# A change to a kernel

A Trainium2 kernel in raw Bass. Each change is traced through the code before it is run; then its result is given, and at the end why.

## The inputs

From the reference program:

~~~python
D_MODEL = 1024
BATCH = 1
SEQ = 512
DEPTH = 2
GRID_W = 64
CTX_LEN = 256
N_MIXERS = 2
N_GLA_LAYERS = (DEPTH + 1) // 2
N_MLA_LAYERS = DEPTH // 2
EPS = 1e-6
GLA_HEADS = 4
GLA_DK = D_MODEL // 2 // GLA_HEADS
GLA_DV = D_MODEL // GLA_HEADS
GLA_GATE_RANK = 16
GLA_GATE_NORMALIZER = 16.0
GLA_CHUNK = 64
GLA_IN = 2 * GLA_HEADS * GLA_DK + 2 * GLA_HEADS * GLA_DV
MLA_HEADS = 8
MLA_NOPE = 128
MLA_ROPE = 64
MLA_QK = MLA_NOPE + MLA_ROPE
MLA_V = 128
MLA_Q_RANK = 384
MLA_KV_RANK = 256
MLA_DOWN = MLA_Q_RANK + MLA_KV_RANK + MLA_ROPE
ROPE_THETA = 10000.0
ROPE_FREQS = MLA_ROPE // 4
Q_BLOCK = 128
D_FF = 2816
CONV_W = 3
HEAD_DIM = 64
SWA_Q_HEADS = 8
SWA_KV_HEADS = 2
WINDOW = 128
BLOCK = 128
DIFF_HEADS = 4
DIFF_QK_DIM = 64
DIFF_V_DIM = 2 * DIFF_QK_DIM
D_FF_2 = ((8 * D_MODEL // 3 + 127) // 128) * 128
CONV_WIDTH = 3
NEG = -1e30
SWA_Q = SWA_Q_HEADS * HEAD_DIM
SWA_KV = SWA_KV_HEADS * HEAD_DIM
DIFF_Q = DIFF_HEADS * 2 * DIFF_QK_DIM
DIFF_V = DIFF_HEADS * DIFF_V_DIM
def setup_inputs(seed=0):
    out = dict(first_inputs(seed))
    for name, value in second_inputs(seed + 1).items():
        if name != "x":
            out[name + "_2"] = value
    return out
def setup_inputs(seed=0):
    import zlib
    import numpy as np
    out = dict(_drawn_inputs(seed))
    spreads = {}
    factors = {'gla_gate_b': 4.126,
     'gla_out_norm': 4.358,
     'mla_q_lora_norm': 8.0,
     'mla_kv_lora_norm': 3.168,
     'mla_q_norm': 8.0,
     'mla_k_norm': 8.0,
     'ffn_conv_b': 3.029,
     'qn_a_2': 8.0,
     'kn_a_2': 8.0,
     'sink_2': 8.0,
     'qn_b_2': 5.516,
     'kn_b_2': 5.922,
     'lk2_2': 4.175,
     'subln_2': 3.916,
     'g_ffn_2': 3.25,
     'conv_b_2': 4.673}
    for name, (base, spread) in spreads.items():
        noise = np.random.default_rng([zlib.crc32(name.encode()), seed]).standard_normal(out[name].shape)
        drawn = base * np.exp(spread * noise) if base else spread * noise
        out[name] = __import__('jax').numpy.asarray(drawn.astype(out[name].dtype))
    for name, factor in factors.items():
        out[name] = (out[name] * factor).astype(out[name].dtype)
    return out
~~~

## The kernel

This version passes the check below. Parts that the changes do not touch are left out, as marked.

~~~python
from contextlib import ExitStack
import numpy as np
import concourse.bass as bass
from concourse import mybir
F32 = mybir.dt.float32
F32R = mybir.dt.float32r
I32 = mybir.dt.int32
ALU = mybir.AluOpType
ACT = mybir.ActivationFunctionType
AX = mybir.AxisListType
P = 128
D = 1024
DT = D // P
NX, NC_ = 512, 256
NT = NX + NC_
SEG_X, SEG_C = (0, NX), (NX, NT)
ALL, ONLY_X = (SEG_X, SEG_C), (SEG_X,)
WIDE = NT + 2
SHIFTED, SHIFTED_X = ((0, WIDE),), ((0, NX + 2),)
# ... lines 20 to 27 left out
NTT = NT // P
LIFT = 20
SLOT = FH * P
ARENA = 32768
RING = 3 * SLOT
# ... lines 33 to 40 stand in the diff
C_ID, C_ONE, C_BLK, C_LAM, C_SEL, C_FIX = 0, 128, 256, 384, 390, 392
PC_COS, PC_SIN, PC_MASK = 128, 640, 1152
# ... lines 43 to 77 left out
    return np.concatenate([fix, gla, axial, plain], axis=1).astype(np.float32)
def wait(eng, point):
    if point is not None:
        eng.wait_ge(*point)
class Counts:
    def __init__(self, sems):
        self.sems, self.n, self.passed = sems, {k: 0 for k in sems}, []
    def at(self, name, lag=0, on=None):
        v = self.n[name] - lag
        return (self.sems[on or name], v) if v > 0 else None
    def next(self, name, by=1):
        self.n[name] += by
        return self.at(name)
    def out(self, name, by=1):
        self.n[name] += by
        self.passed = [*self.passed[-1:], self.at(name)]
        return self.sems[name], by
    def before_last(self):
        return self.passed[0] if len(self.passed) == 2 else None
def columns(w, c, n=P):
    return w[:, c:c + n]
# ... lines 99 to 109 left out
def ffn_tiles(up, down):
    out = []
    for half in range(2):
        for i in range(FH):
            out += [(8, P, lambda g, c=part * FF + (half * FH + i) * P: columns(up(g), c)) for part in range(2)]
        out += [(FH, P, lambda g, r=half * FH * P, c=m * P: columns(down(g)[r:r + FH * P], c)) for m in range(8)]
# ... lines 116 to 129 stand in the diff
        t += [(8, P, lambda g, l=l, c=j * 64: paired(two(g["w_in_2"][l], c, c + 256), 32)) for j in range(4)]
        t += [(8, P, lambda g, l=l, m=m: second_columns(g["w_in_2"][l], m)) for m in range(4, 18)]
        for part in range(2):
# ... lines 133 to 138 stand in the diff
        return ADA_FIRST + b
    return 48 + n // 3 if n % 3 == 0 else 64 + n - n // 3 - 1
def paired_rows(w):
    return np.concatenate([w[a + 64 * j:a + 64 * j + 64] for j in range(4) for a in (0, 256)] + [w[512:]], axis=0)
# ... lines 143 to 176 left out
    return np.concatenate([v, v], axis=1)
# ... lines 178 to 183 left out
    return np.concatenate([v, np.zeros_like(v)], axis=1)
# ... lines 185 to 196 left out
def mla_specs(QN0, QR0, MK0, MV0):
    s = [dict(kind="norm", latent="q", k=3, dmas=2, segs=ONLY_X, half=True, dim=64, gain="qn_rope",
              dst=QR0 + j * NX, rope=QR0 + j * NX) for j in range(4)]
    s += [dict(kind="norm", latent="q", k=3, dmas=1, segs=ONLY_X, half=False, dim=P, gain="qn_nope",
# ... lines 201 to 207 stand in the diff
        return dict(kind="norm", k=8, dmas=dmas, segs=ONLY_X, half=True, dim=64, gain=gain, dst=dst, rope=dst)
    def turned(dst, pitch):
        return dict(kind="turn", k=8, dmas=1, segs=ONLY_X, dst=dst, pitch=pitch)
# ... lines 211 to 216 left out
def build(nc, A, out):
    ctx = ExitStack()
    with ctx:
# ... lines 220 to 226 left out
        WL = sb("w_lo", [P, RING], F32R)
        WH = sb("w_hi", [P, RING], F32R)
        X = sb("X", [P, DT, NT])
        T = sb("temps", [P, 6, NT])
        SQSUM = sb("square_sum", [P, NT])
        CF = sb("fixed_constants", [P, C_FIX])
# ... lines 233 to 251 left out
        START = [0]
# ... lines 253 to 264 left out
        PS = ctx.enter_context(nc.psum_tensor("psum", [P, 8, 512], F32))
# ... lines 266 to 271 left out
        def flat(q):
            return PSF[:, q * 1024:q * 1024 + NT]
# ... lines 274 to 281 left out
        def lin_at(t, segs, slots, upper=0):
            if segs in (SHIFTED, SHIFTED_X) and slots == 4:
                return raw_tile(ALL if segs is SHIFTED else ONLY_X, t - FFN_T[segs is SHIFTED_X])
            if segs is SHIFTED or segs is SHIFTED_X:
                a = t % slots * 1024 + (128 if segs is SHIFTED else 256)
                return PSF[:, a:a + segs[0][1]]
# ... lines 288 to 294 stand in the diff
        def w_hi(t):
            return WH[:, PLACE[t]:PLACE[t] + ROWS[t] * P]
        def w_lo(t):
            return WL[:, PLACE[t]:PLACE[t] + ROWS[t] * P]
        def f_(start, size):
            return AF[:, start:start + size]
        def r_(start, size):
            return AR[:, start:start + size]
# ... lines 303 to 318 left out
        V0, W0, QK0, R0, W2_0, Z1_0 = 18432, 0, 12288, 24576, 30720, 31744
# ... lines 320 to 352 left out
        CN0, LC0, QN0, QR0, MK0, MV0, KPE0, PT0 = 3072, 18560, 12288, 10240, 16384, 22528, 28672, 29440
# ... lines 354 to 358 left out
        SCALED = [ADA_IN[:, 0:NX], ADA_IN[:, NX:2 * NX]]
        QA0, KA0, VA0, QB0, KB0, VB0, PT2, E2 = 8192, 10240, 10752, 11264, 13312, 15360, 17408, 19456
        names = """setup_dma x_in0 x_in1 x_in2 x_in3 x_in4 x_in5 x_in6 x_in7 pc_dma w_in0 w_in1 w_in2 w_in3 w_in4 w_in5 ada_in0 ada_in1 ada_in2 ada_in3 ada_in4 ada_in5 ada_in6 ada_in7 rows_in rows_silu block_in0 block_in1 block_in2 block_in3 late_in0 late_in1 out_dma w2_dma
            vt_in ready act_own dve_own w_hi w_lo lin_done free_a free_v
# ... lines 363 to 369 stand in the diff
        def conv_col(kind, l, tap, part, half, i):
            if kind == 1:
# ... lines 372 to 388 left out
        def decay(h, kind):
# ... lines 390 to 395 stand in the diff
            return QK0 + (h + 4 * v) * NT
        def ffn_sum(t):
            return pair((t + (2 if t == FFN_T[0] else 0)) % 4)
# ... lines 399 to 408 left out
        LATENTS = ((3, NX, LC0, 384, CNQ0), (2, NT, LC0 + 3 * NX, 256, CN0), (1, NT, LC0 + 3 * NX + 2 * NT, 64, None))
        E1 = [T[:, 2 + n, :] for n in range(4)]
        KV_ROOT, KPE_ROOT, KPE_SQ = (f_(a, NT) for a in (6144, 9216, 8448))
        KV_BUFS = [X[:, 3 * t:3 * t + 3, NX:NT] for t in range(2)]
        def thirds(ap):
# ... lines 414 to 425 stand in the diff
        PTB = AF[:, PT2:PT2 + 2048].rearrange("p (t q) -> p t q", q=NX)
# ... lines 427 to 435 left out
        def _(sp):
            C = Counts(sems)
            def load(t):
                if FREED[t] > 0:
                    sp.wait_ge(sems["lin_done"], FREED[t])
                src = weights[START[t]:START[t + 1]].rearrange("(p n) -> p n", p=P)
                sp.dma_start(raw(t), src).then_inc(*C.out(f"w_in{t % N_IN}", 16))
# ... lines 443 to 460 left out
            sp.dma_start(f_(C_ROWS[0], 2048), A["c_rows"]).then_inc(*C.out("rows_in", 16))
# ... lines 462 to 466 left out
            for t in range(4, N_TILES):
# ... lines 468 to 471 left out
                if t == FFN_T[0] + 3:
                    sp.dma_start(f_(C_ROWS[1], 2048), A["c_rows"]).then_inc(*C.out("rows_in", 16))
# ... lines 474 to 476 left out
                if t == FFN_T[1]:
                    sp.wait_ge(sems["rope_made"], MLA_ROPES)
# ... lines 479 to 485 left out
        def _(pool):
            C = Counts(sems)
            pool.dma_start(CF[:, :], const[:, 0:C_FIX]).then_inc(*C.out("setup_dma", 16))
            def swap_rows(to, dst, landed):
                for row in range(2):
                    pool.dma_start(to[row:P:2, :], AF[1 - row:P:2, dst:dst + NX]).then_inc(*C.out(landed, 16))
            def swap(dst, made, turned):
                pool.wait_ge(sems["tail_made"], made)
                if turned >= 2:
                    pool.wait_ge(sems["rope_made"], turned)
                swap_rows(ROTATED[turned % 2], dst, f"rot_in{turned % 2}")
            pool.wait_ge(sems["lin_done"], FFN_T[0] + 2)
# ... lines 498 to 501 left out
            pool.wait_ge(sems["kpe_made"], 1)
            swap_rows(KPE_TURNED, KPE0, "kpe_in")
            specs = mla_specs(QN0, QR0, MK0, MV0)
            for n in range(4):
                swap(specs[n]["rope"], n + 1, n)
            specs = second_specs(QA0, KA0, VA0, QB0, KB0, VB0)
# ... lines 508 to 514 left out
        def _(pe):
            C = Counts(sems)
            ident, ones, blk = CF[:, C_ID:C_ID + P], CF[:, C_ONE:C_ONE + P], CF[:, C_BLK:C_BLK + P]
            mm = pe.matmul
            def linear(n, segs, hi, lo, free, slots, ready=None, between=None, upper=0, inside=None, freed=None):
                tiles = range(C.n["lin_done"], C.n["lin_done"] + n)
                for t in tiles:
                    if inside is None:
                        pe.wait_ge(sems["w_lo"], t + 1)
                    wait(pe, C.at(free, lag=slots - 1) if freed is None else freed or None)
                    C.n[free] += 1
                n_k = ROWS[tiles[0]]
                for k in range(n_k):
# ... lines 528 to 530 left out
                    for t in tiles:
                        if inside is not None and k == 0:
                            pe.wait_ge(sems["w_lo"], t + 1)
# ... lines 534 to 537 left out
                        if k == n_k - 1:
                            last.then_inc(*C.out("lin_done"))
# ... lines 540 to 547 left out
            def norm_sum(segs, at=None):
                dst = at if at is not None else ffn_sum(C.n["lin_done"]) if segs is ALL else PS[:, 4, :]
# ... lines 550 to 573 left out
            hi, lo = hi_of(NT), lo_of(NT)
# ... lines 575 to 588 left out
            def ahead_of(k, t):
                if k + 2 < FIRST and t == 0:
                    modulation(k + 2)
# ... lines 592 to 604 stand in the diff
                    return mm(work(d)[:, a:a + n], AF[64 * d:64 * d + 32, W2_0 + h * P:W2_0 + (h + 1) * P],
                              AF[64 * d:64 * d + 32, Z1_0 + a:Z1_0 + a + n], start=True, stop=True)
                part(0, 512, 256).then_inc(*C.out("z_shared"))
                part(0, 0, 512).then_inc(*C.out("z_done"))
                part(1, 256, 512)
# ... lines 610 to 620 stand in the diff
            Vt = AF[:, V0:V0 + 6 * D].rearrange("p (t v) -> p t v", v=D)
            def turn_keys(h):
# ... lines 623 to 629 left out
            def turn_out(h, free):
                pe.wait_ge(*free)
                pe.wait_ge(*C.next("on_made", NTT))
# ... lines 633 to 636 left out
            def gla_scores(h):
                wait(pe, C.at("o_taken"))
                C.n["o_taken"] += 2
                q, k, ks = lambda d: queries(h, d), lambda d: keys(h, d), lambda d: gla_tile(h, 6 + d)
                def at(d, t):
                    return PS[:, d, t * P:(t + 1) * P] if t < 4 else PS[:, 2, d * 256 + (t - 4) * P:d * 256 + (t - 3) * P]
# ... lines 643 to 709 left out
            def ffn(segs, raw=False):
                nt = width(segs)
                hi, lo = (raw_hi, raw_lo) if raw else (wide_of(0), wide_of(1)) if segs is ALL else (hi_of(nt), lo_of(nt))
                a_hi = lambda k, a, n: r_(act_row(k, nt) + a, n)
                a_lo = lambda k, a, n: r_(act_row(FH + k, nt) + a, n)
                upper = 4 if segs is ONLY_X and not raw else 0
                if raw:
                    linear(1, segs, hi, lo, "free_v", 4, progress("raw_done", 8), between=lambda k: norm_sum(segs) if k == 6 else None)
                else:
# ... lines 719 to 725 left out
                    for n, count in enumerate((0, 1, 2, 3) if segs is ALL else (0, 0, 3, 3)):
                        freed = (sems["up_taken"], base + count) if count else ()
# ... lines 728 to 733 left out
            class Tail:
                def __init__(self):
                    self.n = 0
                def stage2(self, spec, behind):
                    par = self.n % 2
                    self.n += 1
                    pe.wait_ge(*C.at("free_a", lag=behind))
                    wait(pe, C.at("tail_sum", lag=1, on="tail_made"))
                    dst = flat(2 + par)
                    if spec["kind"] == "norm":
                        if spec["segs"] is ALL:
                            dst = pair(2 + par)
                        for s, n in pieces(spec["segs"]):
                            last = mm(dst[:, s:s + n], blk if spec["half"] else ones, T[:, par, s:s + n], start=True, stop=True)
                    else:
# ... lines 749 to 759 stand in the diff
            pe.wait_ge(*C.at("free_v", lag=1))
            linear(1, SHIFTED_X, wide_hi, wide_lo, "down_taken", 2, progress("raw_done", 8),
                   between=lambda k: norm_sum(ALL, pair(2)) if k == 6 else None)
            def latent_sum(m):
                if m == 2:
                    pe.wait_ge(*C.next("kpe_squared"))
                    pe.wait_ge(sems["rs_made"], ROOTS_AHEAD + 1)
                else:
                    pe.wait_ge(*C.next("lat_sum"))
                segs = ONLY_X if m == 0 else ALL
                dst = PS[:, 4, :] if m == 0 else pair(2)
                src = KPE_SQ if m == 2 else SQSUM
# ... lines 772 to 780 left out
            specs = mla_specs(QN0, QR0, MK0, MV0)
            def lin(n, s):
                if n == 0:
                    pe.wait_ge(*C.next("cn_done", 3))
                if n == 12:
                    pe.wait_ge(*C.next("cn_done", 2))
                if s["latent"] == "q":
                    h2, l2 = (lambda k, a, m: r_(CNQ0 + k * NX + a, m)), (lambda k, a, m: r_(CNQ0 + 1536 + k * NX + a, m))
                else:
                    h2, l2 = (lambda k, a, m: r_(CN0 + k * NT + a, m)), (lambda k, a, m: r_(CN0 + 1536 + k * NT + a, m))
                linear(1, s["segs"], h2, l2, "free_a", 2)
                if n == 0:
# ... lines 793 to 802 stand in the diff
                return 2 * (n // 8) + n % 2, n // 2 % 4
            def plain(n):
# ... lines 805 to 817 left out
            def turn(n):
# ... lines 819 to 824 left out
            def values(n):
# ... lines 826 to 829 left out
                for t in range(6):
                    last = mm(PS[:, 2 + h % 2, q * P:(q + 1) * P], VM[:, t, h * P:(h + 1) * P], PT1[n % 4][:, t * P:(t + 1) * P],
# ... lines 832 to 842 stand in the diff
                        values(s - 4)
                    if s + 2 < 32:
# ... lines 845 to 851 left out
            specs = second_specs(QA0, KA0, VA0, QB0, KB0, VB0)
# ... lines 853 to 855 left out
            for l in range(2):
                def sums():
                    norm_sum(ONLY_X)
                    pe.wait_ge(*C.next("lam_in"))
                    mm(PS[:, 5, 0:2], ones, ST[:, 32:34], start=True, stop=True).then_inc(*C.out("lam_sum"))
# ... lines 861 to 863 left out
                def taken_from(n):
                    if specs[n]["kind"] == "norm":
                        pe.wait_ge(sems["tail_rs"], normed + sum(s["kind"] == "norm" for s in specs[:n + 1]))
                    else:
                        pe.wait_ge(sems["tail_made"], tails + n + 1)
                def tail(n):
                    pe.wait_ge(sems["free_a"], first + n + 1)
# ... lines 871 to 877 left out
                    last.then_inc(*C.out("tail_sum"))
                def scores(n):
# ... lines 880 to 883 left out
                    if n == 0:
                        pe.wait_ge(sems["rope_made"], turns + 5)
                        pe.wait_ge(sems["tail_made"], tails + 6)
# ... lines 887 to 893 left out
                def turn(n):
# ... lines 895 to 924 left out
                        pe.wait_ge(sems["rope_made"], turns + 10 + j)
# ... lines 926 to 938 left out
                    def at(k):
                        if n == 0 and k == 3:
                            sums()
                        if p is not None:
                            if k == 0:
                                scores(p)
                            if k == 2:
                                turn(p - 1)
                            if k == 4:
                                values(p - 2)
                                scores(p + 1)
                        if n == 17 and k == 3:
                            wide_scores(0)
                        if n and k == (3 if p is None else 5):
                            tail(n - 1)
                        if n == 17 and k == 6:
                            wide_scores(1)
                        if p is not None:
                            if k == 6:
                                turn(p)
                            if k == 7:
                                values(p - 1)
# ... lines 961 to 967 left out
                def turn(n):
# ... lines 969 to 1023 left out
        def _(act):
            C = Counts(sems)
            eps = CF[:, C_LAM + 5:C_LAM + 6]
            def step(out_, in_, func, signal, after=None, **kw):
                wait(act, after or C.before_last())
                act.activation(out_, in_, func, **kw).then_inc(*C.out(signal))
# ... lines 1030 to 1039 left out
            def ahead():
                t = C.n["lin_done"]
                C.n["lin_done"] += 1
                split_to(t + 2)
                if C.n["w_hi"] == t + 3 and t + 3 < N_TILES and FREED[t + 3] < t:
                    split_to(t + 3)
                return t
# ... lines 1047 to 1111 left out
            def ffn_up(kind, l, half, segs):
                nt = width(segs)
                for i in range(FH):
                    raw = kind == 2
                    for part in range(2):
# ... lines 1117 to 1121 left out
                        if kind == 1 or part == 0:
                            src = SCALED[i % 2] if raw else up_at(t, segs)
                            if raw:
                                act.wait_ge(*C.next("raw_scaled"))
                            elif half == 0 and 2 * i + part < FIRST_RAW:
                                src = raw_taken_to(segs, 2 * i + part)
                                act.wait_ge(*C.next("up_taken"))
                                if i == part == 0:
                                    act.wait_ge(sems["h_done"], (3 if segs is ALL else 4) * DT)
# ... lines 1131 to 1134 left out
                            else:
                                act.wait_ge(*C.at("lin_done"))
# ... lines 1137 to 1191 left out
            def silu_rows(n):
                act.wait_ge(*C.next("rows_in", 16))
                step(f_(C_ROWS[n], 2048), f_(C_ROWS[n], 2048), ACT.Silu, "rows_silu")
# ... lines 1195 to 1200 stand in the diff
                    act.wait_ge(sems["mod_made"], FIRST + MIX_BLOCKS)
                if m == 0:
# ... lines 1203 to 1212 stand in the diff
                    load_set(LN_EXP_SET)
                    softplus(0)
# ... lines 1215 to 1280 left out
            def pipeline(specs, slots, latents):
                for n in range(len(specs) + 1):
                    latents(n)
                    if n < len(specs):
                        par, sp_ = n % 2, specs[n]
                        t = ahead()
                        act.wait_ge(*C.at("lin_done"))
                        wait(act, C.at("tail_sum", on="tail_made"))
                        src, nt = lin_at(t, sp_["segs"], slots), width(sp_["segs"])
                        if sp_["kind"] == "norm":
                            step(T[:, par, 0:nt], src, ACT.Square, "act_own")
                            step(T[:, 2 + par, 0:nt], src, ACT.Copy, "free_a")
                        else:
                            step(T[:, par, 0:nt], src, ACT.Copy, "free_a")
                    if n >= 1:
                        par, sp_ = (n - 1) % 2, specs[n - 1]
                        C.n["tail_sum"] += 1
                        if sp_["kind"] == "norm":
                            act.wait_ge(*C.at("tail_sum"))
                            nt = width(sp_["segs"])
                            src = pair(2 + par) if sp_["segs"] is ALL else PS[:, 4 + 2 * par, :]
                            inverse_root(T[:, 4 + par, 0:nt], src, sp_["dim"], "tail_rs")
# ... lines 1303 to 1305 left out
            def squares(m):
                n_t, nt, base, _, _ = LATENTS[m]
                wait(act, C.at("free_a"))
# ... lines 1309 to 1313 left out
            def latent_high(m):
                n_t, nt, _, _, dst = LATENTS[m]
                for t in range(n_t):
# ... lines 1317 to 1319 left out
                    else:
                        step(r_(dst + t * nt, nt), T[:, 3 if t % 2 == 0 else 5, 0:nt], ACT.Copy, "h_hi")
            def latents(n):
                if n == 0:
                    latent_root(1)
                if n == 1:
# ... lines 1326 to 1331 stand in the diff
                segs = ONLY_X if m < 3 else ALL
                for s in segs:
                    part = down_latent(m)[:, s[0]:s[1]]
                    step(part, part, ACT.Identity, "free_a" if s is segs[-1] else "act_own",
# ... lines 1336 to 1346 left out
            def exps(n):
                b = n % 2
                act.wait_ge(*C.next("nm_made"))
                step(E1[n % 4], flat(2 + b), ACT.Exp, "e_made", scale=SC,
                     bias=ST[:, 16 * b + 1:16 * b + 2], accum_out=ST[:, 16 * b + 2:16 * b + 3])
            def turned(n):
                act.wait_ge(*C.next("tp_done"))
                step(PT1[n % 4], flat(0), ACT.Copy, "pt_made")
# ... lines 1355 to 1363 stand in the diff
                    if p > 4 and p % 4 == 1:
                        outputs(2 * (p // 4 - 1) + s % 2)
            residual(ONLY_X, True, UP_ROWS[ONLY_X])
            ffn(1, 1, ONLY_X, mod_shift(1, 1), gain=later_rows(lambda m: v_("g_attn", m)))
            specs = second_specs(QA0, KA0, VA0, QB0, KB0, VB0)
            SC = 0.125
            for l in range(2):
# ... lines 1371 to 1375 left out
                def squared(n):
                    act.wait_ge(*C.next("raw_scaled"))
                    if n >= 2:
                        act.wait_ge(sems["tail_sum"], summed + n - 1)
                    step(T[:, n % 2, 0:NX], T[:, 2 + n % 2, 0:NX], ACT.Square if specs[n]["kind"] == "norm" else ACT.Copy, "free_a")
                def tail_root(n):
                    if specs[n]["kind"] != "norm":
                        return
                    act.wait_ge(sems["tail_sum"], summed + n + 1)
                    if n >= 2:
                        act.wait_ge(sems["tail_made"], tails + n - 1)
                    inverse_root(T[:, 4 + n % 2, 0:NX], PS[:, 0, :], 64, "tail_rs")
                def exps(n):
                    if n >= 16:
                        return
                    q, w = n % 4, window(n % 4)[1] * P
                    act.wait_ge(*C.next("nm_made"))
                    for hf in range(2):
                        e = f_(E2 + q * 1024 + hf * w, w)
                        step(e, e, ACT.Exp, "act_own", scale=SC, bias=ST[:, 16 * q + 4 + hf:16 * q + 5 + hf],
                             accum_out=ST[:, 16 * q + 8 + hf:16 * q + 9 + hf])
                    step(ST[:, 16 * q + 10:16 * q + 12], ST[:, 16 * q + 6:16 * q + 8], ACT.Exp, "e_made")
# ... lines 1398 to 1470 left out
        def _(dve):
            C = Counts(sems)
            def step(op, signal, *args, after=None, **kw):
                wait(dve, after or C.before_last())
                op(*args, **kw).then_inc(*C.out(signal))
            tt, stt, ts, cp = dve.tensor_tensor, dve.scalar_tensor_tensor, dve.tensor_scalar, dve.tensor_copy
# ... lines 1477 to 1479 left out
                    dve.wait_ge(sems["w_hi"], t + 1)
                    step(tt, "w_lo", w_lo(t), raw(t), w_hi(t).bitcast(F32), ALU.subtract)
            def ahead():
                t = C.n["lin_done"]
                C.n["lin_done"] += 1
                split_to(t + 2)
                return t
            def up_norm(segs, gain, shift):
# ... lines 1488 to 1495 left out
                def taken(j):
                    src = raw_tile(segs, j)
                    dve.wait_ge(sems["lin_done"], t + j + 1)
# ... lines 1499 to 1501 left out
                for k in range(DT):
# ... lines 1503 to 1505 left out
                    for s in segs:
                        hi, lo = [wide_of(n)(k, s[0], seg_n(s)) if segs is ALL else (hi_of, lo_of)[n](NX)(k, s[0], seg_n(s)) for n in range(2)]
# ... lines 1508 to 1580 left out
            def ffn_up(kind, l, half, segs):
                nt = width(segs)
                for i in range(FH):
                    raw = kind == 2
                    for part in range(2):
# ... lines 1586 to 1590 left out
                        src = raw_taken_to(segs, 2 * i + part) if first_raw else up_at(t, segs)
                        if raw and part == 0:
                            dve.wait_ge(*C.at("lin_done"))
                            src = SCALED[i % 2]
# ... lines 1595 to 1630 left out
            def one_gain(k):
# ... lines 1632 to 1637 left out
                wait(dve, C.at("dve_own"))
            def gains(l, kd):
                wait(dve, C.at("mod_made"))
# ... lines 1641 to 1673 left out
            for k in range(FIRST):
# ... lines 1675 to 1681 left out
                if k + 1 < FIRST:
                    rows(k + 1)
# ... lines 1684 to 1690 stand in the diff
                    src = gla_tile(h, d) if h else key_gates(h, d)
                    step(stt, "z_taken", key_gates(h, d), work(d), 0.0, src, ALU.min, ALU.subtract)
# ... lines 1693 to 1727 left out
            for t in range(24):
                if 2 <= t <= MIX_BLOCKS // 2 + 1:
# ... lines 1730 to 1739 stand in the diff
                if t in (21, 22):
                    running_sum(0, t - 21)
# ... lines 1742 to 1790 left out
            dve.wait_ge(sems["lin_done"], 25)
# ... lines 1792 to 1823 left out
            def rotate(dst, key=False):
                r = (C.n["rope_made"] - 1) % 2
                dve.wait_ge(*C.next("kpe_in" if key else f"rot_in{r}", 32))
# ... lines 1827 to 1829 left out
            def pipeline(specs, latents):
                for n in range(len(specs) + 1):
                    latents(n)
                    if n < len(specs):
                        ahead()
                    if 1 <= n <= len(specs):
                        par, s_ = (n - 1) % 2, specs[n - 1]
                        C.n["tail_sum"] += 1
                        nt = width(s_["segs"])
                        if s_["kind"] == "norm":
                            dve.wait_ge(*C.next("tail_rs"))
                            step(stt, "tail_made", f_(s_["dst"], nt), T[:, 2 + par, 0:nt], v_(s_["gain"]), T[:, 4 + par, 0:nt],
                                 ALU.mult, ALU.mult)
                        else:
                            dve.wait_ge(*C.at("tail_sum"))
                            rows = AF[:, s_["dst"]:s_["dst"] + nt // P * s_["pitch"]].rearrange("p (t v) -> p t v", v=s_["pitch"])[:, :, 0:P]
                            step(cp, "tail_made", rows, flat(2 + par)[:, 0:nt].rearrange("p (t v) -> p t v", v=P))
                    if n >= ROPE_LAG and specs[n - ROPE_LAG].get("rope") is not None:
                        rotate(specs[n - ROPE_LAG]["rope"])
            dve.wait_ge(*C.next("rs_made"))
            def taken(m):
                t = C.n["lin_done"] - 1
                src = lin_at(t, SHIFTED_X if m < 3 else SHIFTED, 2)
                dve.wait_ge(*C.at("lin_done"))
# ... lines 1854 to 1858 left out
            def latent_sum(m):
                nt, n_t = NX if m == 0 else NT, 3 - m
                dve.wait_ge(*C.next("lat_sq", n_t))
# ... lines 1862 to 1864 left out
            def latent(m):
                n_t, nt, base, _, dst = LATENTS[m]
# ... lines 1867 to 1873 left out
            def latents(n):
                _, nt, base, _, dst = LATENTS[1]
# ... lines 1876 to 1882 left out
                if n == 2:
                    for t in range(2):
                        dve.wait_ge(*C.next("h_hi"))
                        a = dst + t * nt
                        step(tt, "cn_done", thirds(r_(a + 1536, nt)), KV_BUFS[t], thirds(r_(a, nt).bitcast(F32)), ALU.subtract)
# ... lines 1888 to 1893 stand in the diff
                if m == 2:
                    latent_sum(0)
                if m == 3:
                    latent(0)
# ... lines 1898 to 1901 left out
            def negated_max(n):
                b = n % 2
                if b == 0:
                    dve.wait_ge(*C.next("sc_done"))
                step(dve.reduce_max, "dve_own", ST[:, 16 * b:16 * b + 1], flat(2 + b), AX.X)
                step(ts, "nm_made", ST[:, 16 * b + 1:16 * b + 2], ST[:, 16 * b:16 * b + 1], -SC, None, ALU.mult, after=C.at("dve_own"))
            def probs(n):
                b = n % 2
                dve.wait_ge(*C.next("e_made"))
                step(dve.reciprocal, "dve_own", ST[:, 16 * b + 3:16 * b + 4], ST[:, 16 * b + 2:16 * b + 3])
                step(ts, "p_made", E1[n % 4], E1[n % 4], ST[:, 16 * b + 3:16 * b + 4], None, ALU.mult, after=C.at("dve_own"))
            def low(h):
# ... lines 1914 to 1920 stand in the diff
                    negated_max(2 * p + 1)
# ... lines 1922 to 1930 left out
            specs = second_specs(QA0, KA0, VA0, QB0, KB0, VB0)
            one = lambda m, s: G1S[:, 0:1]
            dve.wait_ge(*C.next("pc_dma", 16))
            for l in range(2):
# ... lines 1935 to 1959 left out
                def probs(n):
                    e, s, w, _ = stats(n)
                    dve.wait_ge(*C.next("e_made"))
                    step(tt, "dve_own", ST[:, s + 12:s + 14], ST[:, s + 8:s + 10], ST[:, s + 10:s + 12], ALU.add)
                    step(dve.reciprocal, "dve_own", ST[:, s + 12:s + 14], ST[:, s + 12:s + 14], after=C.at("dve_own"))
                    step(tt, "p_made", e, e, ST[:, s + 12:s + 14].rearrange("p (h o) -> p h o", o=1).broadcast_to([P, 2, w]), ALU.mult,
                         after=C.at("dve_own"))
# ... lines 1967 to 1970 left out
                def scaled(n):
                    dve.wait_ge(sems["lin_done"], t0 + n + 1)
                    step(tt, "raw_scaled", halves(T[:, 2 + n % 2, 0:NX]), halves(lin_at(t0 + n, ONLY_X, 2, t0)), RS, ALU.mult,
                         after=C.at("tail_made") if n >= 2 else None)
                def tail(n):
                    s_ = specs[n]
                    if s_["kind"] == "norm":
                        dve.wait_ge(*C.next("tail_rs"))
                        step(stt, "tail_made", f_(s_["dst"], NX), T[:, 2 + n % 2, 0:NX], v_(s_["gain"], l), T[:, 4 + n % 2, 0:NX],
                             ALU.mult, ALU.mult)
                    else:
                        dve.wait_ge(sems["tail_sum"], tails + n + 1)
# ... lines 1983 to 2073 left out
~~~

## The check

Each version is built for the chip and then run in the instruction-level simulator with its race detector on. The run must end, and the outputs must be finite and agree with the reference within bounds. A version can fail by a data race, a semaphore race, a deadlock, NaN or inf, wrong values, a read of memory that it has not written, or a refusal by the build. The simulator fills memory that was never written with NaN and refuses most reads of bytes that still belong to an earlier tile. The race detector takes semaphore waits and drains, with what follows from them, as order. Queue order serves between TensorE's matmuls and transposes, except in the row-tile case below; on another engine it does not order a compute instruction's write after an earlier compute instruction's read, whatever the distance. It also counts as data races, when nothing orders them, two engines on one PSUM bank and 32-partition quadrant, reads included; two matmuls from different row tiles of one tiling mode into one bank and quadrant; and two Pool instructions in which different Q7 cores both read or both write the same 16 partitions, the cores being counted from each operand's start partition. A wait on an engine's compute instruction covers its earlier compute instructions. Most reads of SBUF or PSUM bytes last written under another tensor's name are refused, padding included.

## Change 1, to the kernel above

~~~diff
--- before.py
+++ after.py
@@ -33,8 +33,9 @@
 N_IN = 6
 GLA_OUT = 25
 ADA_FIRST, ADA_STEPS, FIRST = 16, 96, 8
-FFN_T = (33, 135)
-PACKED = ((0, 25), (93, 136), (195, 229), (289, 323))
+FFN_T = (33, 129)
+PACKED = ((0, 25), (93, 130), (189, 223), (283, 317))
+V_T = FFN_T[1] - 10
 LN_EXP_SET = 6
 SILU_SET = 18
 LAMBDA_INIT = [0.8 - 0.6 * float(np.exp(-0.3 * l)) for l in range(2)]
@@ -116,14 +117,17 @@
     return out
 def weight_tiles():
     t = [(8, P, lambda g: apart(g["gla_gate_w1"][0, 0], g["gla_gate_w1"][0, 1]))]
-    t += [(8, P, lambda g, c=m * P: columns(g["gla_w_in"][0], c)) for m in range(24)]
+    t += [(8, P, lambda g, c=m * P: columns(g["gla_w_in"][0], c)) for m in range(8)]
+    t += [(8, P, lambda g, r=c * 2 * P, v=D + u * NX: columns(g["gla_w_in"][0][r:r + 2 * P], v, NX)) for u in range(2) for c in range(4)]
+    t += [(8, P, lambda g, c=m * P: columns(g["gla_w_in"][0], c)) for m in range(16, 24)]
     t += [(8, P, lambda g, c=m * P: columns(g["gla_w_out"][0], c)) for m in range(8)]
     t += ffn_tiles(lambda g: g["ffn_w_up"][0], lambda g: g["ffn_w_down"][0])
     t += [(8, P, lambda g, c=m * P: columns(g["mla_w_down"][0], c)) for m in range(5)]
     t += [(8, P, lambda g: paired(two(g["mla_w_down"][0], 640, 640), 16))]
     t += [(3, P, lambda g, c=j * 384 + 128: paired(two(g["mla_w_uq"][0], c, c + 192), 16)) for j in range(4)]
     t += [(3, P, lambda g, c=h * 192: columns(g["mla_w_uq"][0], c)) for h in range(8)]
-    t += [(2, P, lambda g, c=h * 256 + o: columns(g["mla_w_ukv"][0], c)) for o in (0, 128) for h in range(8)]
+    t += [(2, P, lambda g, c=h * 256: columns(g["mla_w_ukv"][0], c)) for h in range(8)]
+    t += [(8, P, lambda g, u=u: value_columns(g["mla_w_ukv"][0], u)) for u in range(2)]
     t += [(8, P, lambda g, c=m * P: columns(g["mla_w_out"][0], c)) for m in range(8)]
     t += ffn_tiles(lambda g: g["ffn_w_up"][1], lambda g: g["ffn_w_down"][1])
     for l in range(2):
@@ -133,6 +137,8 @@
             t += [(4, P, lambda g, l=l, r=part * 512, c=m * P: columns(paired_rows(g["w_out_2"][l])[r:r + 512], c)) for m in range(8)]
         t += ffn_tiles(lambda g, l=l: g["w_up_2"][l], lambda g, l=l: g["w_down_2"][l])
     return t
+def value_columns(w, u):
+    return np.concatenate([columns(w, h * 256 + 128) for h in range(4 * u, 4 * u + 4)], axis=1)
 def vector_rows(b):
     n = b - 32
     if n < 0:
@@ -201,7 +207,6 @@
                dst=QN0 + h * NX) for h in range(8)]
     s += [dict(kind="norm", latent="kv", k=2, dmas=1, segs=ALL, half=False, dim=P, gain="kn_nope",
                dst=MK0 + h * NT) for h in range(8)]
-    s += [dict(kind="turn", latent="kv", k=2, dmas=1, segs=ALL, dst=MV0 + h * P, pitch=D) for h in range(8)]
     return s
 def second_specs(QA0, KA0, VA0, QB0, KB0, VB0):
     def normed(dst, gain, dmas=1):
@@ -288,7 +293,7 @@
             if segs is ALL:
                 return pair((t + upper + (2 if FFN_T[0] <= t < FFN_T[0] + 60 else 0)) % slots)
             if slots == 4:
-                return PS[:, upper + t % 4, :]
+                return PS[:, upper + (t - FFN_T[1] + 3) % 4, :]
             return PS[:, (upper + 2 * (t - upper)) % 4, :] if upper else PS[:, 2 * (t % 2), :]
         def raw(t):
             return RAW[:, PLACE[t]:PLACE[t] + ROWS[t] * P]
@@ -363,7 +368,7 @@
             tr_done cs_made ada_done ada_turned rows_made mod_made res_sq sq_added sum_done rs_made t_made h_hi h_done
             vt_done z_shared z_done z_taken l_made b_made exps_made ends_made ks_made lk_made qk_made q2_made kt_done kt_made sc_done mt_made
             state_done upd o_done o_taken sq_made on_made ot_done ot_taken gated u_made silu_made prod_made act_hi act_ready
-            tail_sum tail_rs tail_made rot_in0 rot_in1 kpe_in rope_made down_taken up_taken lat_sq lat_sum kpe_squared cn_done kpe_made
+            tail_sum tail_rs tail_made rot_in0 rot_in1 kpe_in rope_made down_taken v_done v_even v_odd up_taken lat_sq lat_sum kpe_squared cn_done kpe_made
             nm_made e_made p_made tp_done pt_made pv_done y_hi y_done od_made
             lam_in lam_sum lam_exp sub_rs zero_made raw_hi raw_done raw_scaled dve_gate""".split()
         sems = {n: ctx.enter_context(nc.semaphore(n)) for n in names}
@@ -390,6 +395,8 @@
             return DEC[:, h % 2, kind * 2 * NCH:(kind + 1) * 2 * NCH].rearrange("p (d c) -> p d c", d=2)
         def tile_decay(h):
             return DEC[:, h % 2, 6 * NCH:7 * NCH].rearrange("p (d t) -> p d t", d=2)
+        def gla_value_bank(u, r):
+            return PS[:, ((4, 5, 6, 7, 2, 3), (0, 1, 4, 5, 6, 7))[u][r], :]
         def r_tile(h, v):
             return R0 + (2 * h + v) * NT
         def y_tile(h, v):
@@ -414,12 +421,18 @@
             return ap.rearrange("p (a b) -> p a b", a=3)
         ROOTS_AHEAD = 4
         DOWN_RS = X[:, 0:3, NX:NT]
+        def value_bank(i):
+            return PS[:, (2, 3, 0, 1)[i % 4], :]
+        def value_ready(i):
+            return (sems["lin_done"], V_T + 1 + i // 6) if i % 6 == 5 else (sems["v_done"], i + int(i < 5))
+        def value_rows(i):
+            return f_(MV0 + i % 6 * D + i // 6 * NX, NX)
         def down_latent(m):
             return f_(LC0 + (m * NX if m < 3 else 3 * NX + (m - 3) * NT), NX if m < 3 else NT)
         def down_shift(m):
             return ST[:, 48 + 2 * m:50 + 2 * m]
         MLA_ROPES, ROPES, ROPE_LAG = 5, 13, 4
-        MLA_TAILS = 28
+        MLA_TAILS = 20
         KPE_TURNED = f_(8448, NX)
         ROTATED = [ADA_IN[:, 0:NX], ADA_IN[:, NX:2 * NX]]
         PT1 = [AF[:, PT0 + i * NT:PT0 + (i + 1) * NT] for i in range(4)]
@@ -592,13 +605,28 @@
                 if k + 2 < FIRST and t == 2:
                     turn_modulation(k + 2)
             linear(3, ALL, hi, lo, "free_a", 4, progress("h_done", 8), inside=ahead_of)
-            def turn_v(s, behind):
-                pe.wait_ge(*C.at("free_a", lag=behind))
-                wait(pe, C.at("vt_done"))
-                C.n["vt_done"] += 1
-                for t in range(6):
-                    last = pe.transpose(flat(2)[:, t * P:(t + 1) * P], T[:, s, t * P:(t + 1) * P], ident)
-                last.then_inc(*C.out("tr_done"))
+            def values_tile(u, c):
+                t = C.n["lin_done"]
+                pe.wait_ge(sems["w_lo"], t + 1)
+                for r in range(NTT):
+                    if c == 0:
+                        if u == 0 and r == 4:
+                            pe.wait_ge(*C.at("free_a", lag=1))
+                        if u == 1 and r == 0:
+                            pe.wait_ge(*C.at("free_a"))
+                        if u == 1 and r >= 2:
+                            pe.wait_ge(sems["vt_done"], r - 1)
+                    rows = slice(r * P, (r + 1) * P)
+                    for k in range(2):
+                        w = slice(k * NX, (k + 1) * NX)
+                        h, l = hi(2 * c + k)[:, rows], lo(2 * c + k)[:, rows]
+                        mm(gla_value_bank(u, r), h, w_hi(t)[:, w], start=(c == 0 and k == 0), stop=False)
+                        mm(gla_value_bank(u, r), l, w_hi(t)[:, w], start=False, stop=False)
+                        last = mm(gla_value_bank(u, r), h, w_lo(t)[:, w], start=False, stop=(c == 3 and k == 1))
+                    if r == NTT - 1:
+                        last.then_inc(*C.out("lin_done"))
+                    elif c == 3:
+                        last.then_inc(*C.out("tr_done"))
             def decays(h):
                 wait(pe, C.at("kt_made"))
                 def part(d, a, n):
@@ -610,11 +638,14 @@
                 pe.wait_ge(*C.at("z_shared"))
                 part(1, 0, 256).then_inc(*C.out("z_done"))
             for m in range(2, 24):
+                if 8 <= m <= 15:
+                    values_tile((m - 8) // 4, (m - 8) % 4)
+                    continue
+                if m in (16, 17):
+                    pe.wait_ge(sems["vt_done"], 6 if m == 16 else 8)
                 linear(1, ALL, hi, lo, "free_a", 2)
-                if 9 <= m <= 16:
-                    turn_v((m - 1) % 2, 1)
                 if m == 18:
-                    pe.wait_ge(*C.at("vt_done"))
+                    pe.wait_ge(*C.next("vt_done", 2 * NTT))
                     pe.wait_ge(*C.next("w2_dma", 16))
                     decays(0)
             pe.wait_ge(*C.at("free_a"))
@@ -749,11 +780,13 @@
                         for t in range(width(spec["segs"]) // P):
                             last = pe.transpose(dst[:, t * P:(t + 1) * P], T[:, par, t * P:(t + 1) * P], ident)
                     last.then_inc(*C.out("tail_sum"))
-            def pipeline(specs, lin):
+            def pipeline(specs, lin, beside):
                 tail = Tail()
                 for n in range(len(specs) + 1):
                     if n < len(specs):
                         lin(n, specs[n])
+                    else:
+                        beside()
                     if n >= 1:
                         tail.stage2(specs[n - 1], int(n < len(specs)))
             wide_hi, wide_lo = raw_of(DOWN_ROWS, 0), raw_of(DOWN_ROWS, 1)
@@ -793,10 +826,26 @@
                     latent_sum(2)
                 if n == 1:
                     pe.wait_ge(sems["rs_made"], ROOTS_AHEAD + 2)
-            pipeline(specs, lin)
-            pe.wait_ge(*C.at("tail_sum", on="tail_made"))
-            pe.wait_ge(sems["rope_made"], MLA_ROPES)
-            pe.wait_ge(*C.at("free_a"))
+            def value_row(i):
+                t = C.n["lin_done"]
+                if i % 6 == 0:
+                    pe.wait_ge(sems["w_lo"], t + 1)
+                if i < 4:
+                    pe.wait_ge(*C.at("free_a", lag=int(i < 2)))
+                else:
+                    pe.wait_ge(sems["v_odd" if i % 2 else "v_even"], i // 2 - 1)
+                a = CN0 + i % 6 * P
+                for k in range(2):
+                    w = slice(k * NX, (k + 1) * NX)
+                    rows_hi, rows_lo = r_(a + k * NT, P), r_(a + 1536 + k * NT, P)
+                    mm(value_bank(i), rows_hi, w_hi(t)[:, w], start=(k == 0), stop=False)
+                    mm(value_bank(i), rows_lo, w_hi(t)[:, w], start=False, stop=False)
+                    last = mm(value_bank(i), rows_hi, w_lo(t)[:, w], start=False, stop=(k == 1))
+                last.then_inc(*C.out("lin_done" if i % 6 == 5 else "v_done"))
+            def first_values():
+                value_row(0)
+                value_row(1)
+            pipeline(specs, lin, first_values)
             VM = AF[:, MV0:MV0 + 6 * D].rearrange("p (t v) -> p t v", v=D)
             first = C.n["nm_made"]
             def block_of(n):
@@ -832,11 +881,20 @@
                               start=(t == 0), stop=(t == 5))
                 if q == 3:
                     last.then_inc(*C.out("pv_done"))
+            for i in range(2, 6):
+                value_row(i)
+            pe.wait_ge(*C.at("tail_sum", on="tail_made"))
+            pe.wait_ge(sems["rope_made"], MLA_ROPES)
             plain(0)
             plain(1)
             rotated(0)
+            for i in range(6, 12):
+                value_row(i)
             for p in range(18):
                 for s in (2 * p, 2 * p + 1):
+                    if s == 2:
+                        pe.wait_ge(*C.next("v_even", 6))
+                        pe.wait_ge(*C.next("v_odd", 6))
                     if 2 <= s < 34:
                         turn(s - 2)
                     if s >= 4:
@@ -1195,6 +1253,11 @@
             silu_rows(0)
             for m in range(25):
                 t = ahead()
+                if 9 <= m <= 16:
+                    for r in range(NTT if m in (12, 16) else 0):
+                        act.wait_ge(*(C.next("tr_done") if r < NTT - 1 else C.at("lin_done")))
+                        step(f_(V0 + r * D + (m - 9) // 4 * NX, NX), gla_value_bank((m - 9) // 4, r), ACT.Copy, "vt_done")
+                    continue
                 act.wait_ge(*C.at("lin_done"))
                 src = lin_at(t, ALL, 4 if m < 3 else 2)
                 if m == 17:
@@ -1203,10 +1266,6 @@
                     step(f_(Z1_0, NT), src, ACT.Identity, "free_a", bias=v_("gate_one"))
                 elif m <= 8:
                     step(f_(QK0 + (m - 1) * NT, NT), src, ACT.Copy, "free_a")
-                elif m <= 16:
-                    if m >= 11:
-                        act.wait_ge(*C.next("tr_done"))
-                    step(T[:, (m - 1) % 2, :], src, ACT.Copy, "free_a")
                 else:
                     step(f_(R0 + (m - 17) * NT, NT), src, ACT.Silu, "free_a")
                 if m == 19:
@@ -1326,6 +1385,12 @@
                     latent_root(2)
                 if n == 2:
                     latent_high(1)
+                if n == 20:
+                    ahead()
+                    value_row(0)
+            def value_row(i):
+                act.wait_ge(*value_ready(i))
+                step(value_rows(i), value_bank(i), ACT.Copy, "v_even")
             for m in range(6):
                 ahead()
                 act.wait_ge(*C.next("down_taken"))
@@ -1355,9 +1420,17 @@
             def outputs(h):
                 act.wait_ge(*C.next("pv_done"))
                 step(r_(h * NX, NX), PS[:, 2 + h % 2, :], ACT.Copy, "y_hi")
+            value_row(2)
+            value_row(4)
+            ahead()
+            exps(0)
+            value_row(6)
+            exps(1)
+            value_row(8)
+            value_row(10)
             for p in range(18):
                 for s in (2 * p, 2 * p + 1):
-                    if s < 32:
+                    if 2 <= s < 32:
                         exps(s)
                     if 2 <= s < 34:
                         turned(s - 2)
@@ -1684,7 +1757,6 @@
                 first_low(k)
                 if k == 6:
                     split_to(3)
-            Vt = AF[:, V0:V0 + 6 * D].rearrange("p (t v) -> p t v", v=D)
             def log_gates(h):
                 for d in range(2):
                     dve.wait_ge(*C.next("l_made"))
@@ -1730,10 +1802,6 @@
                     modulation(2 * t - 4)
                     modulation(2 * t - 3)
                 ahead()
-                if 10 <= t <= 17:
-                    dve.wait_ge(*C.next("tr_done"))
-                    step(cp, "vt_done", Vt[:, :, (t - 10) * P:(t - 9) * P],
-                         flat(2).rearrange("p (t v) -> p t v", v=P))
                 if t == 20:
                     log_gates(0)
                     dve.wait_ge(*C.next("pc_dma", 16))
@@ -1888,6 +1956,12 @@
                 if n == ROPE_LAG:
                     dve.wait_ge(*C.next("pc_dma", 16))
                     rotate(KPE0, True)
+                if n == 20:
+                    ahead()
+                    value_row(1)
+            def value_row(i):
+                dve.wait_ge(*value_ready(i))
+                step(cp, "v_odd", value_rows(i), value_bank(i))
             for m in range(6):
                 ahead()
                 taken(m)
@@ -1914,7 +1988,17 @@
                 dve.wait_ge(*C.next("y_hi"))
                 step(tt, "y_done", r_(8 * NX + h * NX, NX), PS[:, 2 + h % 2, :], r_(h * NX, NX).bitcast(F32), ALU.subtract)
             C.n["sc_done"] = 3 * GH
-            for p in range(18):
+            value_row(3)
+            value_row(5)
+            ahead()
+            negated_max(0)
+            negated_max(1)
+            value_row(7)
+            probs(0)
+            value_row(9)
+            probs(1)
+            value_row(11)
+            for p in range(1, 18):
                 ended = 2 * (p // 4 - 1) if p > 4 and p % 4 == 1 else None
                 if p < 16:
                     negated_max(2 * p)
~~~

### Trace

1. Hunks in order.
 - Constants: `FFN_T[1]` 135→129, `PACKED` shifted, new `V_T` = 119.
 - `weight_tiles`: GLA value tiles 9..16 become 256×512 blocks. Eight MLA value tiles become two from `value_columns`.
 - `mla_specs`: the eight "turn" specs go, 28→20.
 - `lin_at`, slots 4: bank index now counted from `FFN_T[1]`.
 - New semaphores `v_done`, `v_even`, `v_odd`; bank, ready and row helpers; `MLA_TAILS` 20.
 - PE GLA: `turn_v` becomes `values_tile`, with new `tr_done`/`vt_done` counts.
 - PE MLA: `pipeline(..., beside)`, `value_row`, moved waits.
 - ACT: V copies at m=12 and 16; even value rows; `exps(0)`, `exps(1)` peeled.
 - DVE: V copies removed; odd value rows; p=0 peeled.

2. Tile numbering. From 93: 5+1+4+8+8 = 26, so the value tiles are 119 and 120 and `V_T` = 119 is right. Eight output tiles follow, 121..128, and the FFN starts at 129. 129+60 = 189, +34 = 223, +60 = 283, +34 = 317, which matches `PACKED` with its one extra tile in (93,130).

3. Does the shift of 6 move any bank? `t % 2` is unchanged, `w_in{t % N_IN}` is unchanged (6 mod 6), and `2 * (t - upper)` moves by 12 or 0. Only mod 4 would move: old 135%4 = 3, new `(t - FFN_T[1] + 3) % 4` gives 3 at t=129. Same banks as before.

4. Shapes. Rows c·256..+256 by 512 columns is 131072 elements = 8·128·128, the size of a `(8, P)` tile. `value_columns` gives 256×512 as well. `w_hi(t)` is 1024 wide, and slices k·512 are read as contraction block k. The packing function is left out, so whether it lays out (2,128,512) that way cannot be read. `hi(2 * c + k)` is called with one argument where other calls pass three; `hi_of` is left out too.

5. GLA operands. `hi(2c+k)[:, rows]` is 128 channels × 128 tokens, stationary; the weight slice is 128×512, moving. The output is tokens × 512 fp32, exactly one bank, within the Trainium skill's PSUM rule of one bank per matmul. `start` is set only at c=0, k=0, so one clear per bank and one group per bank. Six open groups sit in six different banks.

6. GLA u=0, tiles 9..12, banks 4,5,6,7,2,3. After tile 8 PE's `free_a` count is 9. Banks 4,5 held tile 2; the linear of tile 8 waited for 7 frees. Bank 2 held tile 7: `C.at("free_a", lag=1)` is 8, so tiles 0..7 are free. Nothing printed uses banks 6,7 in this loop before.

7. GLA u=1, banks 0,1,4,5,6,7. r=0 waits for `free_a` 9, freeing tile 8's banks 0,1. r=2 waits for `vt_done` 1 (bank 4 copied), and r=5 for 4 (bank 7). Later c trips reuse the same banks that nobody reads until c=3.

8. `tr_done` counting: PE gives 5 per u (r=0..4 at c=3) and r=5 gives `lin_done`. ACT at m=12 takes 1..5 and then `lin_done` 13; at m=16 takes 6..10 and 17. PE's sixth bank of u=0 is tile 12, so 13 is right.

9. After the values: tile 17 uses pair(1), banks 2,3, and waits for `vt_done` 6, which covers r=4,5 of u=0. Tile 18 uses pair(0) and waits for 8, which covers r=0,1 of u=1. ACT adds no `free_a` in m 9..16 and PE counts none, so tile 17 is the 10th on both sides; tile 19 waits for 10. `decays(0)` follows `vt_done` 12, replacing the old wait, and covers all of V and banks 4..7.

10. V bytes: V0 + r·1024 + u·512, six rows, end 24576 = R0. ACT now writes them instead of DVE. Could an earlier DVE read of the same bytes be unordered? ACT's first write follows PE's tile 12, which waits for `w_lo` 13, split by DVE at t=10; DVE work before that is covered. The removed DVE wait on `tr_done` guarded only the removed copy.

11. MLA bank hand-over. Specs use tiles 99..118; 117 is pair(1), 118 is pair(0). Rows 0,1 go to banks 2,3 after `free_a` lag 1 (tile 117 free). Rows 2,3 go to banks 0,1 after the full count. Row 4 to bank 2 needs `v_even` 1 (row 0); row 7 to bank 1 needs `v_odd` 2 (row 3); row 11 to bank 1 needs `v_odd` 4 (row 7). All match i-4.

12. Readiness: `v_done` reaches 1..5 for rows 0..4 and 6..10 for rows 6..10; `value_ready` asks i+1 below 5 and i above. Rows 5 and 11 ask `lin_done` 120 and 121. Each semaphore has one incrementing engine, so no increments mix.

13. Deadlock at n=20? ACT waits for row 0 and DVE for row 1 before their last tail. PE issues both rows before `stage2(specs[19])`, needing only `free_a` from n=18 and `w_lo` 120, split at tile 117. ACT's `ahead` there asks for tile 121: 119..121 are 3072 words, plus at most 1023 lost at a wrap, under the 4224 ring, so it need not wait for 119. That closes.

14. Afterwards PE runs rows 2..5, then `plain(0)`, `plain(1)`, `rotated(0)`, then rows 6..11. Row 10 needs ACT row 6, behind `exps(0)`, behind DVE `negated_max(0)`, whose scores PE has already issued. Row 11 needs DVE row 7, after `negated_max(1)`. DVE `probs(0)` needs only `exps(0)`. No cycle. The removed `free_a` wait is met by row 2. The p=0 body partly lies in lines left out; the printed peel keeps its two maxima and probabilities.

15. PE at s=2 waits for six of each `v_` count before `turn(0)` writes banks 0,1 and before `values` reads VM. Row 10 or 11 cannot still be under copy.

16. Does anything overwrite the latent at CN0 (3072..6144) while late rows read it? The outputs write `r_(h * NX, NX)` and 4096 onward, but only after `pv_done`, which PE gives after all its value rows. VM, 22528..28672, lies beyond the latents' end at 22400; layout i%6·D + i//6·512 equals the old h·128 with pitch D.

17. Score banks 4..7: the last tail sum is read by ACT before `tail_rs`, then `tail_made`, and PE waits for all tails before `plain(0)`. `exps(0)` writes T[2] only after `nm_made`, behind DVE's last tail.

18. Weighing: every bank reuse and count closes on a printed line. The riskiest access is PE's reuse of banks 4..7 at u=1, closed by `pe.wait_ge(sems["vt_done"], r - 1)`. What remains is the unseen packing and `hi_of`. The forecast is a pass.

Verdict before the run: it passes the check (chance of passing: 80 in 100).

### Result

The version failed with a data race.

~~~text
PsumBankConflict: PSUM bank conflict (core 0): PE WRITE(psum) and the earlier DVE READ(psum) both use PSUM bank 1, partitions 0-31, and nothing orders them: the earlier instruction is DVE instruction #1438 and engine PE is only synchronized with DVE instructions through #1437.
Prior Instruction I-24066 : DVE TensorScalarPtr wait:S[raw_done]>=29 out=[dt.float32@X_set+4608:[[6144, 128], [1, 512]]] in=[dt.float32@psum_set+512:[[4096, 128], [1, 512]], dt.float32@modulation_set+188:[[192, 128], [1, 1]], dt.float32@X_set+4608:[[6144, 128], [1, 512]]] op0=AluOpType.mult reverse0=False op1=AluOpType.add reverse1=False apply_transpose=False is_tensor_scalar_addr=False is_scalar_tensor_tensor=True is_tensor_tensor_scan=False negate_second_output=False  update:S[free_v]++1
Current Instruction I-9954 :  PE Matmult wait:S[raw_done]>=25 out=[dt.float32@psum_set+512:[[4096, 128], [1, 512]]] in=[dt.float32r@arena_r_set+24576:[[32768, 128], [1, 512]], dt.float32r@w_hi_set+2816:[[4224, 128], [1, 128]]] start_tensor_calc=True stop_tensor_calc=False tile_size=(128, 128) tile_position=(0, 0) 
~~~

## Trying a fix

The earlier access is DVE reading bank 1 into `X_set+4608`, chunk 6 (6·768), after `raw_done` 29. The current one is PE's matmul into bank 1 after `raw_done` 25, likely the next mixer's first projection, tile 189. `lin_at` with slots 2 starts at `upper`, which is a tile number (`t0`). Change 1 moved `FFN_T[1]` by 6, so `t0` went from 195 to 189 and its bank from 3 to 1. Step 3 followed only `2 * (t - upper)`. Likely down tile 187 sits in bank (187 - 126) % 4 = 1, two tiles back, while PE's wait likely covers four. Layer 1 has the same slip: tiles 283 and 281 share bank 3. The start must shift as the four-slot rotation does; one expression serves every engine, without another wait.

~~~diff
--- before.py
+++ after.py
@@ -295,5 +295,5 @@
             if slots == 4:
                 return PS[:, upper + (t - FFN_T[1] + 3) % 4, :]
-            return PS[:, (upper + 2 * (t - upper)) % 4, :] if upper else PS[:, 2 * (t % 2), :]
+            return PS[:, (upper - FFN_T[1] + 3 + 2 * (t - upper)) % 4, :] if upper else PS[:, 2 * (t % 2), :]
         def raw(t):
             return RAW[:, PLACE[t]:PLACE[t] + ROWS[t] * P]
~~~

Tile 189 now gets bank 63 % 4 = 3 and tile 283 bank 157 % 4 = 1, the banks of tiles 195 and 289 in the passing version. Each equals the bank of the tile four back, whose release the wait likely covers. No count or space changes. The risk is a left-out line that computes the bank by itself, or a second fault in the new value code or weight ring; the run reached layer 0 of the second mixers before failing. Chance of passing: 86 in 100.

The patched version passed the check.

The pass confirms that the starting bank was the fault, and no second one shows. The patch cures it and gives up nothing: no wait is added, and the value blocks and freed tile numbers stay. That the matmul belongs to tile 189 rests on left-out lines. How far PE's wait reaches was guessed too, but the message settles what matters: PE is ordered after DVE's instruction #1437, the one just before the read of chunk 6, and so after the earlier read of chunk 4. Layer 1's identical slip was mended by the same line, which no run tested alone, and the patched version was not run on a chip.

## Why change 1 failed

The check's rule decides: two engines on one PSUM bank and quadrant must be ordered. Before the change the first projection took the bank of down tile m=4, which DVE reads before it reads m=6's. On a chip, the Trainium skill's PSUM page says such collisions are not arbitrated and give an error and wrong data; an early `start=True` write would also destroy the unread sum.

The trace in hindsight. Step 3 failed: "`2 * (t - upper)` moves by 12 or 0." It treated part of the expression as the whole. The printed DVE call `lin_at(t0 + n, ONLY_X, 2, t0)` passes a tile number in the `upper` place, so "Same banks as before" was false.

One evaluation at the junction would have shown it: the last down tiles 185..188 sit in banks 3, 0, 1, 2. The passing version gave the next tile the oldest of these, 3, and the same formula, left unchanged, gives tile 189 bank 1, which DVE may still be reading. Step 18's claim that every bank reuse closes falls with step 3.

To carry over. When tiles are renumbered, evaluate every PSUM bank formula in full, base term included, with old and new numbers at each junction between two formulas. A shift that preserves parity can still swap banks modulo 4.
